# A change to a kernel

A Trainium2 kernel in Tile for eight cores. Each change is traced through the code before it is run; then its result is given, and at the end why.

## The inputs

From the reference program:

~~~python
D_MODEL = 1024
BATCH = 1
SEQ = 512
DEPTH = 1
DEC_BATCH = 1
DEC_SEQ = 1024
PAST_LEN = 128
GRID_W = 64
HEAD_DIM = 64
RMS_EPS = 1e-6
NEG_INF = -1e30
NA_HEADS = 8
NA_WIN_ROWS = 8
NA_WIN_COLS = 16
NA_COL_BLOCK = 16
NA_KEY_COLS = NA_COL_BLOCK + NA_WIN_COLS
DIFF_HEADS = 4
DIFF_Q_BLOCK = 128
DIL_PAIRS = ((128, 1), (512, 4), (2048, 16))
DIL_GROUPS = 3
DIL_HEADS = 4
DIL_Q_BLOCK = 64
A_W = NA_HEADS * HEAD_DIM
B_QK = DIFF_HEADS * 2 * HEAD_DIM
B_W = DIFF_HEADS * 2 * HEAD_DIM
C_QKV = DIL_GROUPS * DIL_HEADS * HEAD_DIM
C_W = DIL_HEADS * HEAD_DIM
N_BRANCH = 3
IN_SPLITS = (A_W, A_W, A_W, A_W, B_QK, B_QK, B_W, B_W, C_QKV, C_QKV, C_QKV, C_W, N_BRANCH * D_MODEL)
IN_WIDTH = 4 * A_W + 2 * B_QK + 2 * B_W + 3 * C_QKV + C_W + N_BRANCH * D_MODEL
kernel_name = 'hybrid_natten_diff_dilated_encoder'
_drawn_inputs = setup_float32
def setup_float32(seed: int = 0) -> dict:
    key = jax.random.key(0)
    ks = jax.random.split(key, 13)
    f32 = jnp.float32
    nrm = lambda k_, shape: jax.random.normal(k_, shape, dtype=f32)
    return {
        'x_prompt': nrm(ks[0], (BATCH, SEQ, D_MODEL)),
        'x_sample': nrm(ks[1], (DEC_BATCH, DEC_SEQ, D_MODEL)),
        'g_norm': 1.0 + 0.05 * nrm(ks[2], (DEPTH, D_MODEL)),
        'w_in': nrm(ks[3], (DEPTH, D_MODEL, IN_WIDTH)) * D_MODEL ** -0.5,
        'b_gate': 0.1 * nrm(ks[4], (DEPTH, N_BRANCH, D_MODEL)),
        'rpb': 0.1 * nrm(ks[5], (DEPTH, NA_HEADS, 2 * NA_WIN_ROWS - 1, 2 * NA_WIN_COLS - 1)),
        'lam_qk': 0.1 * nrm(ks[6], (DEPTH, 4, HEAD_DIM)),
        'g_diff': 1.0 + 0.05 * nrm(ks[7], (DEPTH, 2 * HEAD_DIM)),
        'w_br_a': nrm(ks[8], (DEPTH, A_W, D_MODEL)) * A_W ** -0.5,
        'w_br_b': nrm(ks[9], (DEPTH, B_W, D_MODEL)) * B_W ** -0.5,
        'w_br_c': nrm(ks[10], (DEPTH, C_W, D_MODEL)) * C_W ** -0.5,
        'w_out': nrm(ks[11], (DEPTH, D_MODEL, D_MODEL)) * D_MODEL ** -0.5,
        'g_final': 1.0 + 0.05 * nrm(ks[12], (D_MODEL,)),
    }
def setup_float32(seed=0):
    import zlib
    import numpy as np
    out = dict(_drawn_inputs(seed))
    spreads = {}
    factors = {'b_gate': 5.637, 'rpb': 8.0, 'g_diff': 4.317}
    for name, (base, spread) in spreads.items():
        noise = np.random.default_rng([zlib.crc32(name.encode()), seed]).standard_normal(out[name].shape)
        drawn = base * np.exp(spread * noise) if base else spread * noise
        out[name] = __import__('jax').numpy.asarray(drawn.astype(out[name].dtype))
    for name, factor in factors.items():
        out[name] = (out[name] * factor).astype(out[name].dtype)
    return out
def setup_inputs():
    return {k: jnp.asarray(v).astype(jnp.bfloat16) for k, v in setup_float32(0).items()}
~~~

## The kernel

This version passes the check below.

~~~python
import numpy as np
import ml_dtypes
import concourse.bass as bass
from concourse import mybir
from concourse.libnrt import PhysicalAddress
from concourse.replica_groups import get_dma_mask_from_physical, logical_to_physical_core_id
BF = mybir.dt.bfloat16
F32 = mybir.dt.float32
F16 = mybir.dt.float16
AF = mybir.ActivationFunctionType
ALU = mybir.AluOpType
AX = mybir.AxisListType
GROUP = [list(range(8))]
NEG = -1e30
LAM_INIT = 0.2
EPS = 1e-6
def input_shard_spec():
    ax = ("core_a", "core_b", "hbm")
    return {"x_prompt": (None, ax, None), "x_sample": (None, ax, None)}
def _slopes(n):
    return 2.0 ** (-8.0 * np.arange(1, n + 1) / n)
def _table_b():
    out = np.zeros((8, 128, 1792), np.float16)
    a = np.arange(128)[:, None]
    f = np.arange(1792)[None, :]
    for c in range(8):
        out[c] = -_slopes(4)[c // 2] * np.abs(2 * a + (c % 2) - (f - 768))
    return out
def _table_c():
    out = np.zeros((8, 128, 1152), np.float32)
    a = np.arange(128)[:, None]
    sl = _slopes(12)
    for c in range(8):
        h, par = c // 2, c % 2
        d = np.arange(512)[None, :] - 128 - (2 * a + par)
        out[c, :, 0:512] = np.where(np.abs(d) <= 64, -np.float32(sl[h]) * np.abs(d), NEG)
        d = np.arange(384)[None, :] - 128 - a
        out[c, :, 512:896] = np.where(np.abs(d) <= 64, -np.float32(sl[4 + h]) * 4 * np.abs(d), NEG)
        kk = np.arange(128)[None, :]
        for o, m in ((896, 2), (1024, 4)):
            d = kk // m - a // m
            out[c, :, o:o + 128] = np.where(kk % m == a % m, -np.float32(sl[8 + h]) * 16 * np.abs(d), NEG)
    return out
A_KINDS = ((0, 0, 8, 16), (0, 12, 0, 16), (8, 12, 4, 16))
A_NK = (256, 384, 384)
A_OFF = (0, 256, 640)
def _mask_a():
    out = np.zeros((128, 3, 1024), np.float32)
    for kind in range(3):
        rows = 8 if kind == 0 else 16
        q0 = 8 if kind == 2 else 0
        k0 = 4 if kind == 2 else 0
        nr = A_NK[kind] // 32
        for ci, (cb, ks) in enumerate(((0, 0), (1, 8), (3, 32))):
            for r in range(8):
                qr = q0 + r
                rs = min(max(qr - 4, 0), rows - 8)
                for c in range(16):
                    qc = cb * 16 + c
                    qs = min(max(qc - 8, 0), 48)
                    kr = (k0 + np.arange(nr))[:, None]
                    kc = (ks + np.arange(32))[None, :]
                    ok = (kr >= rs) & (kr < rs + 8) & (kc >= qs) & (kc < qs + 16)
                    out[r * 16 + c, ci, A_OFF[kind]:A_OFF[kind] + nr * 32] = np.where(ok, 0.0, NEG).reshape(-1)
    return out.astype(ml_dtypes.bfloat16)
def _sel_a():
    out = np.zeros((128, 8, 128), np.float32)
    for cb, ks in enumerate((0, 8, 24, 32)):
        for b2 in range(2):
            for rr in range(2):
                for j in range(32):
                    out[64 * rr + ks + j, cb * 2 + b2, 32 * (2 * b2 + rr) + j] = 1.0
    return out.astype(ml_dtypes.bfloat16)
C_QA, C_K0, C_KA, C_ZA, C_KB, C_QB, C_Q1, C_Q0, C_K1, C_K2, C_ZC, C_Q2, C_ZB, C_VB, C_V0, C_VA, C_V1, C_V2 = (
    0, 64, 128, 192, 256, 384, 512, 576, 640, 704, 768, 832, 896, 1024, 1152, 1216, 1280, 1344)
NW = 1408
def kernel(tc, ins, outs):
    nc = tc.nc
    spool = tc.sbuf_pool(name="const", bufs=1)
    wpool = tc.sbuf_pool(name="work", bufs=2)
    ppool = tc.psum_pool(name="ps", bufs=1)
    dpool = tc.tile_pool(name="dr", bufs=1, space=bass.MemoryType.DRAM)
    with spool as sp, wpool as wp, ppool as pp, dpool as dp:
        _body(tc, nc, ins, outs, sp, wp, pp, dp)
def _body(tc, nc, ins, outs, sp, wp, pp, dp):
    V, S, G, T, Y = nc.vector, nc.scalar, nc.gpsimd, nc.tensor, nc.sync
    load = {"v": 0.0, "s": 0.0}
    def evac(out, in_, n, scale=None, fast=False):
        cv = n * (0.6 if fast else 1.1) + 80
        cs = n * 0.87 + 110
        if load["v"] + cv <= load["s"] + cs:
            load["v"] += cv
            if scale is None:
                return V.tensor_copy(out, in_)
            return V.tensor_scalar_mul(out, in_, scale)
        load["s"] += cs
        if scale is None:
            return S.copy(out, in_)
        return S.activation(out, in_, AF.Copy, scale=scale)
    def mm_ps(shape, name, dt=F32):
        return pp.tile(shape, dt, name=name, tag="mm", bufs=2)
    with tc.block(schedule_with_timeline_sim=True):
        eps = sp.tile([128, 1], F32, name="eps")
        V.memset(eps[:], EPS)
        S.activation(eps[:], eps[:], AF.Square)
        xs = sp.tile([128, 1024], BF, name="xs", tag="xs")
        xp = sp.tile([64, 1024], BF, name="xp", tag="xp")
        Y.dma_start(out=xs[:], in_=ins["x_sample"][0])
        Y.dma_start(out=xp[:], in_=ins["x_prompt"][0])
        gn = sp.tile([128, 8], BF, name="gn")
        S.dma_start(out=gn[:], in_=ins["g_norm"][0].rearrange("(k p) -> p k", p=128))
        ident = sp.tile([128, 128], BF, name="ident")
        idt = nc.inline_tensor(np.eye(128, dtype=ml_dtypes.bfloat16), "idt")
        S.dma_start(out=ident[:], in_=idt[:, :])
        lq = sp.tile([128, 4, 64], BF, name="lq")
        S.dma_start(out=lq[:], in_=ins["lam_qk"][0:1].rearrange("o a b -> o (a b)").to_broadcast([128, 256]).rearrange("p (a b) -> p a b", a=4))
        gd = sp.tile([128, 1], BF, name="gd")
        S.dma_start(out=gd[:], in_=ins["g_diff"][0].rearrange("(p o) -> p o", o=1))
        bg = sp.tile([24, 128], BF, name="bg")
        S.dma_start(out=bg[:], in_=ins["b_gate"][0].rearrange("b (k p) -> (b k) p", p=128))
        tpid = T.partition_id()
        par = T.snap(tpid % 2)
        pid = Y.partition_id()
        hid = Y.snap(pid // 2)
        win = ins["w_in"][0].rearrange("(k p) c -> p k c", p=128)
        w1 = sp.tile([128, 8, 1024], BF, name="w1", tag="big3")
        w2 = sp.tile([128, 8, NW - 1024], BF, name="w2", tag="w2")
        def wc(k, col, n):
            return w1[:, k, col:col + n] if col < 1024 else w2[:, k, col - 1024:col - 1024 + n]
        def ldw(col, off, n, reg, mul):
            Y.dma_start(out=wc(slice(None), col, n), in_=win[:, :, bass.ds(reg * mul + off, n)])
        oc = lambda base, g: base + g * 256
        tabB = sp.tile([128, 1792], F16, name="tabB")
        tb = nc.inline_tensor(_table_b(), "tabB_c")
        ldw(C_QB, 2048, 128, hid, 128)
        ldw(C_KB, 2560, 128, hid, 128)
        tabC = sp.tile([128, 1152], F32, name="tabC")
        tcc_ = nc.inline_tensor(_table_c(), "tabC_c")
        bias = sp.tile([128, 3, 1024], BF, name="biasA")
        selA = sp.tile([128, 8, 128], BF, name="selA", tag="selA")
        gfb = sp.tile([128, 1024], BF, name="gfb")
        gfp = sp.tile([128, 512], BF, name="gfp")
        mhalf = sp.tile([128, 1], F32, name="mhalf")
        V.memset(mhalf[:], -0.5)
        giS = sp.tile([128, 8, 128], BF, name="giS", tag="mTs")
        giP = sp.tile([128, 8, 64], BF, name="giP", tag="mTp")
        hS = sp.tile([128, 8, 1024], BF, name="hS", tag="big1")
        hP = sp.tile([128, 8, 512], BF, name="hP", tag="big2")
        id2 = sp.tile([128, 128], BF, name="id2")
        V.tensor_scalar_mul(id2[:], ident[:], 2.0)
        gnf = sp.tile([128, 8], F32, name="gnf")
        V.tensor_copy(gnf[:], gn[:])
        for (xt, n, gi) in ((xs, 128, giS), (xp, 64, giP)):
            ss = wp.tile([128, 1], F32, name="ss0")
            jk = wp.tile([128, 1024], BF, name="jk")
            if n == 64:
                S.activation(jk[0:n, :], xt[:], AF.Square, scale=1.0 / 32, accum_out=ss[0:n, :])
                V.tensor_scalar_add(ss[0:n, :], ss[0:n, :], EPS)
            else:
                V.tensor_tensor_reduce(out=jk[0:n, :], in0=xt[:], in1=xt[:], op0=ALU.mult, op1=ALU.add, scale=1.0 / 1024, scalar=EPS, accum_out=ss[0:n, :])
            rs = wp.tile([128, 1], F32, name="rs0")
            G.tensor_tensor(rs[0:n, :], ss[0:n, :], mhalf[0:n, :], op=ALU.pow)
            dg = wp.tile([128, 128], BF, name="dg")
            V.tensor_scalar_mul(dg[0:n, 0:n], ident[0:n, 0:n], rs[0:n, :])
            for kh in range(2):
                pt = pp.tile([128, 4, n], F32, name="pt0", tag="T", bufs=2)
                for k in range(4):
                    T.matmul(pt[:, k, :], xt[:, (4 * kh + k) * 128:(4 * kh + k + 1) * 128], dg[0:n, 0:n], start=True, stop=True)
                if kh == 0 or n == 64:
                    V.tensor_tensor(gi[:, 4 * kh:4 * kh + 4, :], pt[:], gnf[:, 4 * kh:4 * kh + 4].unsqueeze(2).to_broadcast([128, 4, n]), op=ALU.mult)
                else:
                    for k in range(4):
                        S.activation(gi[:, 4 + k, :], pt[:, k, :], AF.Copy, scale=gnf[:, 4 + k:5 + k])
        with tc.collective(replica_groups=GROUP, shared_outs=[hS[:], hP[:]], sems=3) as cc:
            for sem, ht, gi, ks in ((cc.sems[0], hS, giS, slice(0, 4)), (cc.sems[1], hS, giS, slice(4, 8)), (cc.sems[2], hP, giP, slice(0, 8))):
                inc = cc.remote_dma_broadcast_einops(ht[:, ks, :], gi[:, ks, :], remote_sem=sem, repeat="R p k t -> S p k (R t)")
                cc.wait_inc(sem, inc, acquire=[ht[:, ks, :]])
        xrs = sp.tile([128, 1024], BF, name="xrs", tag="xs")
        xrp = sp.tile([128, 512], BF, name="xrp", tag="xp")
        for t in (selA[0:1, 0, 0:1], bias[0:1, 0, 0:1], gfb[0:1, 0:1], gfp[0:1, 0:1], gfp[64:65, 0:1], xrs[0:1, 0:1], xrs[64:65, 0:1], xrp[0:1, 0:1], xrp[32:33, 0:1], xrp[64:65, 0:1], xrp[96:97, 0:1]):
            G.tensor_copy(t, hS[0:1, 7, 0:1])
        V.tensor_copy(tabC[0:1, 0:1], hS[0:1, 0, 0:1])
        V.tensor_copy(tabB[0:1, 0:1], hS[0:1, 0, 0:1])
        V.tensor_copy(w2[0:1, 0, 0:384], hS[0:1, 0, 0:384])
        V.tensor_copy(w1[0:1, 0, 0:256], hS[0:1, 0, 0:256])
        V.tensor_copy(w1[0:1, 0, 512:1024], hS[0:1, 0, 0:512])
        Y.dma_start(out=tabB[:], in_=tb[bass.ds(pid, 1), :, :].rearrange("o p f -> (o p) f"))
        ldw(C_VB, 3072, 128, hid, 128)
        ldw(C_V0, oc(5632, 0), 64, hid, 64)
        ldw(C_VA, 1024, 64, pid, 64)
        ldw(C_K1, oc(4864, 1), 64, hid, 64)
        ldw(C_K2, oc(4864, 2), 64, hid, 64)
        ldw(C_ZC, 6400, 64, hid, 64)
        ldw(C_Q2, oc(4096, 2), 64, hid, 64)
        ldw(C_Q1, oc(4096, 1), 64, hid, 64)
        ldw(C_Q0, oc(4096, 0), 64, hid, 64)
        ldw(C_V1, oc(5632, 1), 64, hid, 64)
        ldw(C_V2, oc(5632, 2), 64, hid, 64)
        Y.dma_start(out=tabC[:], in_=tcc_[bass.ds(pid, 1), :, :].rearrange("o p f -> (o p) f"))
        ldw(C_ZB, 3584, 128, hid, 128)
        ldw(C_QA, 0, 64, pid, 64)
        ldw(C_K0, oc(4864, 0), 64, hid, 64)
        ldw(C_KA, 512, 64, pid, 64)
        ldw(C_ZA, 1536, 64, pid, 64)
        mk = nc.inline_tensor(_mask_a(), "maskA_c")
        def tables_c():
            Y.dma_start(out=selA[:], in_=sA[:, :, :])
            Y.dma_start(out=bias[:], in_=mk[:, :, :])
        def tables():
            for r in range(8):
                G.dma_start(out=ub[r * 16:(r + 1) * 16, :, :], in_=band[:, :, 7 - r:23 - r, :].rearrange("p c a b -> p c (a b)"))
            for kind in range(3):
                n = A_NK[kind]
                o = 0 if kind == 2 else 128
                bv = bias[:, :, A_OFF[kind]:A_OFF[kind] + n]
                G.tensor_tensor(bv, bv, ub[:, :, o:o + n], op=ALU.add)
        ub = sp.tile([128, 3, 512], BF, name="ub", tag="recvs")
        sA = nc.inline_tensor(_sel_a(), "selA_c")
        band = sp.tile([16, 3, 23, 32], BF, name="band", tag="tg")
        def band_build():
            z = wp.tile([1, 640], BF, name="z640", bufs=1)
            V.memset(z[:], 0.0)
            rpd = dp.tile([1, 640], BF, name="rpd")
            S.dma_start(out=rpd[:], in_=z[:])
            flip = wp.tile([16, 16], BF, name="flip", bufs=1)
            fl = nc.inline_tensor(np.eye(16, dtype=ml_dtypes.bfloat16)[::-1].copy(), "flip_c")
            S.dma_start(out=flip[:], in_=fl[:, :])
            apid = S.partition_id()
            S.dma_start(out=rpd[:, 64:529], in_=ins["rpb"][0, bass.ds(apid, 1), :, :].rearrange("o a b -> o (a b)"))
            br = wp.tile([16, 15, 48], BF, name="br", bufs=1)
            S.dma_start(out=br[:], in_=bass.AP(tensor=rpd[:].tensor, offset=rpd[:].offset + 64 - 16, ap=[[1, 16], [31, 15], [1, 48]]))
            V.memset(band[:], 0.0)
            for lo, hi in ((0, 10), (10, 15)):
                pf = mm_ps([128, 480], "pfl")
                n = (hi - lo) * 48
                T.matmul(pf[0:16, 0:n], flip[:], br[:, lo:hi, :].rearrange("p a b -> p (a b)"), start=True, stop=True)
                pv = pf[0:16, 0:n].rearrange("p (a b) -> p a b", b=48)
                for ci in range(3):
                    V.tensor_copy(band[:, ci, 4 + lo:4 + hi, :], pv[:, :, 16 - 8 * ci:48 - 8 * ci])
        lprod = sp.tile([128, 2, 64], F32, name="lprod")
        lsum = sp.tile([128, 2], F32, name="lsum")
        V.tensor_tensor(lprod[:], lq[:, 0:4:2, :], lq[:, 1:4:2, :], op=ALU.mult)
        V.tensor_reduce(lsum[:], lprod[:], axis=AX.X, op=ALU.add)
        lexp = sp.tile([128, 2], F32, name="lexp")
        S.activation(lexp[:], lsum[:], AF.Exp)
        nlam = sp.tile([128, 1], F32, name="nlam")
        V.tensor_tensor(nlam[:], lexp[:, 1:2], lexp[:, 0:1], op=ALU.subtract)
        V.tensor_scalar_add(nlam[:], nlam[:], -LAM_INIT)
        gdf = sp.tile([128, 1], F32, name="gdf")
        V.tensor_scalar_mul(gdf[:], gd[:], 0.5 * (1.0 - LAM_INIT))
        bgf = sp.tile([128, 24], F32, name="bgf")
        pbg = pp.tile([128, 24], BF, name="pbg", tag="T", bufs=2)
        T.transpose(pbg[:], bg[:], ident[0:24, 0:24])
        V.tensor_scalar_mul(bgf[:], pbg[:], 0.5)
        sqk = sp.tile([128, 1], F32, name="sqk")
        V.memset(sqk[0:64, :], 0.125)
        V.memset(sqk[64:128, :], 1.0)
        class Seq:
            pass
        seqs = []
        for nm in ("s", "p"):
            q = Seq()
            q.nm = nm
            q.L = 1024 if nm == "s" else 512
            q.h = hS if nm == "s" else hP
            q.per = q.L // 8
            q.own = q.L // 2
            q.nb = q.own // 128
            q.rows = q.L // 64
            seqs.append(q)
        def h_all(q, k, t0, n):
            return q.h[:, k, t0:t0 + n]
        def h_own(q, k, a0, n):
            return q.h[:].rearrange("p k (a two) -> p k a two", two=2)[:, k, a0:a0 + n, bass.ds(par, 1)]
        def silu(out, ps, n, p0, p1):
            th = wp.tile([128, 512], F32, name="th")
            S.activation(th[p0:p1, 0:n], ps, AF.Tanh, scale=0.5)
            V.scalar_tensor_tensor(out, th[p0:p1, 0:n], 1.0, ps, op0=ALU.add, op1=ALU.mult)
            load["v"] += n * 1.1 + 80
            load["s"] += n * 0.87 + 110
        def project(q):
            nm = q.nm
            L, own = q.L, q.own
            pack = sp.tile([128, 8 * L], BF, name="pack" + nm, tag="pack" + nm)
            pad = sp.tile([128, 4 * own], BF, name="pad" + nm)
            at = [0]
            def take(n):
                at[0] += n
                return pack[:, at[0] - n:at[0]]
            q.qak0, q.kb, q.zz = take(L), take(L), take(L)
            q.k12 = take(own)
            lo0 = at[0]
            q.qb1, q.q2p, q.q0p = take(own), take(own), take(own)
            q.zb = take(own)
            q.qb0, q.ka, q.q1p = pad[:, 0:own], pad[:, own:3 * own], pad[:, 3 * own:4 * own]
            for z in (pad[64:128, 0:own], pack[0:64, lo0:lo0 + own], pad[64:128, own:4 * own], pack[0:64, lo0 + own:lo0 + 3 * own]):
                G.tensor_copy(z[0:1, 0:1], giS[0:1, 7, 0:1])
                G.memset(z, 0.0)
            q.vb0 = take(2 * L).rearrange("p (b f) -> p b f", f=256)
            q.va = sp.tile([128, L], BF, name="va" + nm)[:].rearrange("p (g c f) -> p g c f", c=4, f=64)
            def t_all(col, fn):
                for t0 in range(0, q.L, 512):
                    ps = mm_ps([128, 512], "pj")
                    for k in range(8):
                        T.matmul(ps[:], wc(k, col, 128), h_all(q, k, t0, 512), start=(k == 0), stop=(k == 7))
                    fn(ps, t0, 512)
            def t_own(col, fn):
                n = q.own
                ps = mm_ps([128, 512], "pj")
                for k in range(8):
                    T.matmul(ps[:, 0:n], wc(k, col, 128), h_own(q, k, 0, n), start=(k == 0), stop=(k == 7))
                fn(ps, 0, n)
            def f_kaza(ps, t0, n):
                evac(q.ka[0:64, t0:t0 + n], ps[0:64, 0:n], n)
                silu(q.zz[64:128, t0:t0 + n], ps[64:128, 0:n], n, 64, 128)
            def f_zcq2(ps, t0, n):
                silu(q.zz[0:64, 0:n], ps[0:64, 0:n], n, 0, 64)
                evac(q.q2p[64:128, 0:n], ps[64:128, 0:n], n, 0.125)
            def f_qb(ps, t0, n):
                evac(q.qb0[0:64, 0:n], ps[0:64, 0:n], n, 0.125)
                evac(q.qb1[64:128, 0:n], ps[64:128, 0:n], n, 0.125)
            def f_q10(ps, t0, n):
                evac(q.q1p[0:64, 0:n], ps[0:64, 0:n], n, 0.125)
                evac(q.q0p[64:128, 0:n], ps[64:128, 0:n], n, 0.125)
            nb1 = q.own // 256
            q.nb1 = nb1
            q.v1 = sp.tile([128, 2 * nb1, 64], BF, name="v1" + nm)
            nu = q.own // 128
            q.nu = nu
            q.v2 = sp.tile([128, nu, 64], BF, name="v2" + nm)
            def proj_c12():
                t_own(C_K1, lambda ps, t0, n: evac(q.k12[:], ps[:, 0:n], n))
                t_own(C_ZC, f_zcq2)
                t_own(C_Q1, f_q10)
                vt = wp.tile([128, 512], BF, name="vt", tag="hn", bufs=2)
                t_own(C_V1, lambda ps, t0, n: evac(vt[:, 0:n], ps[:, 0:n], n))
                pt = pp.tile([128, 2 * nb1 + nu, 128], BF, name="ptv", tag="T", bufs=2)
                for c in range(2):
                    for b in range(nb1):
                        T.transpose(pt[:, c * nb1 + b, :], vt[:, 0:q.own].rearrange("p (m two) -> p m two", two=2)[:, b * 128:(b + 1) * 128, c], ident[:])
                for u in range(nu):
                    T.transpose(pt[:, 2 * nb1 + u, :], vt[:, 0:q.own].rearrange("p (n u) -> p n u", u=nu)[:, :, u], ident[:])
                evac(q.v1[:], pt[:, 0:2 * nb1, 0:64], 128 * nb1, fast=True)
                evac(q.v2[:], pt[:, 2 * nb1:, 64:128], 64 * nu, fast=True)
            def proj_qak0():
                t_all(C_QA, lambda ps, t0, n: evac(q.qak0[:].rearrange("p (b r c) -> p r b c", b=4, c=16)[:, t0 // 64:t0 // 64 + 8],
                                                   ps[:].rearrange("p (r b c) -> p r b c", b=4, c=16), n, sqk[:]))
            def proj_v():
                for b in range(q.L // 128):
                    ps = mm_ps([128, 256], "pv")
                    for k in range(8):
                        T.matmul(ps[:], h_all(q, k, b * 128, 128), wc(k, C_VB, 256), start=(k == 0), stop=(k == 7))
                    evac(q.vb0[:, b, :], ps[:], 256)
            def proj_qb():
                t_own(C_QB, f_qb)
                t_all(C_KB, lambda ps, t0, n: evac(q.kb[:, t0:t0 + n], ps[:, 0:n], n))
            def proj_zb():
                t_own(C_ZB, lambda ps, t0, n: silu(q.zb[:], ps[:, 0:n], n, 0, 128))
            def proj_a():
                t_all(C_KA, f_kaza)
                ng = q.rows // 4
                for cb in range(4):
                    ps = mm_ps([128, ng, 64], "pv")
                    for b2 in range(2):
                        T.matmul(ps[:], selA[:, cb * 2 + b2, :], q.vb0[:, b2::2, 192:256], start=(b2 == 0), stop=(b2 == 1))
                    evac(q.va[:, :, cb, :], ps[:], 64 * ng)
            q.proj_c12, q.proj_qak0, q.proj_v, q.proj_qb, q.proj_zb, q.proj_a = proj_c12, proj_qak0, proj_v, proj_qb, proj_zb, proj_a
        def softmax(ps, n, tab, m_out, l_out):
            s = wp.tile([128, 1024], F32, name="s", bufs=3)
            V.tensor_tensor_reduce(out=s[:, 0:n], in0=ps, in1=tab, op0=ALU.add, op1=ALU.max, scale=1.0, scalar=-3e38, accum_out=m_out)
            load["v"] += n * 1.05 + 130
            nmx = wp.tile([128, 1], F32, name="nmx", bufs=4)
            V.tensor_scalar_mul(nmx[:], m_out, -1.0)
            P = wp.tile([128, 1024], BF, name="P", bufs=3)
            S.activation(P[:, 0:n], s[:, 0:n], AF.Exp, bias=nmx[:], accum_out=l_out)
            load["s"] += n * 0.87 + 230
            return P
        def transp(P, n):
            nch = n // 128
            pt = pp.tile([128, 8, 128], BF, name="pt", tag="T", bufs=2)
            for j in range(nch):
                T.transpose(pt[:, j, :], P[:, j * 128:(j + 1) * 128], ident[:])
            PT = wp.tile([128, 8, 128], BF, name="PT", bufs=2)
            evac(PT[:, 0:nch, :], pt[:, 0:nch, :], n, fast=True)
            return PT
        def stages(q):
            q.hw = q.own // 8
            q.stage = sp.tile([128, 8, 3 * q.hw], BF, name="stage" + q.nm)
            q.recv = sp.tile([128, 8, 3 * q.hw], BF, name="recv" + q.nm, tag="recv" + q.nm)
            G.tensor_copy(q.stage[0:1, 0, 2 * q.hw:2 * q.hw + 1], giS[0:1, 7, 0:1])
            G.memset(q.stage[0:64, :, 2 * q.hw:3 * q.hw], 0.0)
        def unit(dst, ql, kr, n, tab, vs):
            ps = pp.tile([128, 512], F32, name="sc", tag="S", bufs=3)
            T.matmul(ps[:, 0:n], ql, kr, start=True, stop=True)
            P = softmax(ps[:, 0:n], n, tab, dst[:, 64:65], dst[:, 65:66])
            PT = transp(P, n)
            o = pp.tile([128, 64], F32, name="o", tag="O", bufs=1)
            for j in range(n // 128):
                T.matmul(o[:], PT[:, j, :], vs[j], start=(j == 0), stop=(j == n // 128 - 1))
            evac(dst[:, 0:64], o[:], 64)
        def attend_c12(q):
            nm = q.nm
            q.og = sp.tile([128, 3, q.nb, 66], F32, name="og" + nm)
            o1 = sp.tile([128, 2 * q.nb1, 66], F32, name="o1" + nm)
            o2 = sp.tile([128, q.nu, 66], F32, name="o2" + nm)
            for c in range(2):
                qv = q.q1p.rearrange("p (m two) -> p m two", two=2)[:, :, c]
                kv = q.k12.rearrange("p (m two) -> p m two", two=2)[:, :, c]
                n = q.own // 2
                for b in range(q.nb1):
                    c0 = 512 + 128 - 128 * b
                    unit(o1[:, c * q.nb1 + b, :], qv[:, b * 128:(b + 1) * 128], kv, n, tabC[:, c0:c0 + n],
                         [q.v1[:, c * q.nb1 + j, :] for j in range(q.nb1)])
            t2 = 896 if nm == "s" else 1024
            for u in range(q.nu):
                uv = lambda t: t.rearrange("p (n u) -> p n u", u=q.nu)[:, :, u]
                unit(o2[:, u, :], uv(q.q2p), uv(q.k12), 128, tabC[:, t2:t2 + 128], [q.v2[:, u, :]])
            d1 = dp.tile([q.own, 66], F32, name="d1" + nm)
            d2 = dp.tile([q.own, 66], F32, name="d2" + nm)
            for c in range(2):
                Y.dma_start(out=d1[:].rearrange("(b p two) f -> two p b f", two=2, p=128)[c], in_=o1[:, c * q.nb1:(c + 1) * q.nb1, :])
            Y.dma_start(out=d2[:].rearrange("(n u) f -> n u f", u=q.nu), in_=o2[:])
            Y.dma_start(out=q.og[:, 1, :, :], in_=d1[:].rearrange("(b p) f -> p b f", p=128))
            Y.dma_start(out=q.og[:, 2, :, :], in_=d2[:].rearrange("(b p) f -> p b f", p=128))
        def attend_c0(q):
            for i in range(q.nb):
                lo, hi = max(0, 256 * i - 128), min(q.L, 256 * i + 384)
                c0 = lo - (256 * i - 128)
                unit(q.og[:, 0, i, :], q.q0p[:, i * 128:(i + 1) * 128], q.qak0.rearrange("p (b r c) -> p r b c", b=4, c=16)[:, lo // 64:hi // 64], hi - lo, tabC[:, c0:c0 + hi - lo],
                     [q.vb0[:, j, 128:192] for j in range(lo // 128, hi // 128)])
        def merge_c(q):
            nm, nb, og = q.nm, q.nb, q.og
            M = wp.tile([128, 4], F32, name="cM")
            V.tensor_reduce(M[:, 0:nb], og[:, :, :, 64].rearrange("p g b -> p b g"), axis=AX.X, op=ALU.max)
            d = wp.tile([128, 3, 4], F32, name="cd")
            for g in range(3):
                V.tensor_tensor(d[:, g, 0:nb], og[:, g, :, 64], M[:, 0:nb], op=ALU.subtract)
            e = wp.tile([128, 3, 4], F32, name="ce")
            S.activation(e[:, :, 0:nb], d[:, :, 0:nb], AF.Exp)
            el = wp.tile([128, 3, 4], F32, name="cel")
            V.tensor_tensor(el[:, :, 0:nb], e[:, :, 0:nb], og[:, :, :, 65], op=ALU.mult)
            den = wp.tile([128, 4], F32, name="cden")
            V.tensor_reduce(den[:, 0:nb], el[:, :, 0:nb].rearrange("p g b -> p b g"), axis=AX.X, op=ALU.add)
            V.reciprocal(den[:, 0:nb], den[:, 0:nb])
            V.tensor_scalar_mul(den[:, 0:nb], den[:, 0:nb], 0.5)
            y = wp.tile([128, 4, 64], F32, name="cy")
            t = wp.tile([128, 4, 64], F32, name="ct")
            yb = sp.tile([128, nb, 128], BF, name="cyb" + nm)
            G.memset(yb[:, :, 64:128], 0.0)
            for g in range(3):
                V.tensor_tensor(e[:, g, 0:nb], e[:, g, 0:nb], den[:, 0:nb], op=ALU.mult)
                V.tensor_tensor((y if g == 0 else t)[:, 0:nb, :], og[:, g, :, 0:64], e[:, g, 0:nb].unsqueeze(2).to_broadcast([128, nb, 64]), op=ALU.mult)
                if g:
                    V.tensor_tensor((y if g == 1 else yb)[:, 0:nb, 0:64], y[:, 0:nb, :], t[:, 0:nb, :], op=ALU.add)
            load["v"] += 2500
            pt = pp.tile([128, 4, 128], BF, name="ptc", tag="T", bufs=2)
            for i in range(nb):
                T.transpose(pt[:, i, :], yb[:, i, :], ident[:])
            V.tensor_tensor(q.stage[0:64, :, q.hw:2 * q.hw], pt[0:64, 0:nb, :].rearrange("p b (s a) -> p (b s) a", a=q.hw),
                            q.zz[0:64, 0:q.own].rearrange("p (s a) -> p s a", a=q.hw), op=ALU.mult)
        yas = [sp.tile([128, 128], BF, name="ya%d" % i) for i in range(2)]
        yat = [0]
        for y in yas:
            G.memset(y[:, 0:64], 0.0)
        def attend_a(q):
            for kind, q0, k0 in (((1, 0, 0), (2, 8, 4)) if q.nm == "s" else ((0, 0, 0),)):
                n = A_NK[kind]
                nr = n // 32
                for cb in range(4):
                    ks = (0, 8, 24, 32)[cb]
                    ci = (0, 1, 1, 2)[cb]
                    ps = pp.tile([128, 512], F32, name="sc", tag="S", bufs=3)
                    ql = q.qak0[:, cb * q.rows * 16 + q0 * 16:cb * q.rows * 16 + q0 * 16 + 128]
                    kr = q.ka.rearrange("p (r c) -> p r c", c=64)[:, k0:k0 + nr, ks:ks + 32]
                    T.matmul(ps[:, 0:n], ql, kr, start=True, stop=True)
                    st = wp.tile([128, 4], F32, name="sta", bufs=4)
                    P = softmax(ps[:, 0:n], n, bias[:, ci, A_OFF[kind]:A_OFF[kind] + n], st[:, 0:1], st[:, 1:2])
                    PT = transp(P, n)
                    V.reciprocal(st[:, 2:3], st[:, 1:2])
                    V.tensor_scalar_mul(st[:, 2:3], st[:, 2:3], 0.5)
                    o = pp.tile([128, 64], F32, name="o", tag="O", bufs=1)
                    for j in range(n // 128):
                        T.matmul(o[:], PT[:, j, :], q.va[:, k0 // 4 + j, cb, :], start=(j == 0), stop=(j == n // 128 - 1))
                    y = yas[yat[0] % 2]
                    yat[0] += 1
                    evac(y[:, 64:128], o[:], 64, st[:, 2:3])
                    pt = pp.tile([128, 128], BF, name="pta", tag="T", bufs=2)
                    T.transpose(pt[:], y[:], ident[:])
                    zin = q.zz[64:128, :].rearrange("p (r c) -> p r c", c=64)[:, q0:q0 + 8, cb * 16:cb * 16 + 16]
                    hw = q.hw
                    if q.nm == "s":
                        dst = q.stage[64:128, q0 // 2:q0 // 2 + 4, hw:3 * hw].rearrange("p s (w c) -> p s w c", c=64)[:, :, :, cb * 16:cb * 16 + 16]
                        V.tensor_tensor(dst, pt[64:128, :].rearrange("p (s w c) -> p s w c", w=2, c=16), zin.rearrange("p (s w) c -> p s w c", w=2), op=ALU.mult)
                    else:
                        dst = q.stage[64:128, :, hw + cb * 16:hw + cb * 16 + 16]
                        V.tensor_tensor(dst, pt[64:128, :].rearrange("p (s c) -> p s c", c=16), zin, op=ALU.mult)
                    load["v"] += 500
        def attend_b(q, before_gate):
            L = q.L
            before_gate()
            for i in range(q.nb):
                st = wp.tile([128, 16], F32, name="stb", bufs=3)
                ss = []
                pss = {}
                for hf in range(L // 512):
                    for m in range(2):
                        ps = pp.tile([128, 512], F32, name="sc", tag="S", bufs=3)
                        pss[m, hf] = ps
                        T.matmul(ps[:], (q.qb0, q.qb1)[m][:, i * 128:(i + 1) * 128], q.kb[:, hf * 512:hf * 512 + 512], start=True, stop=True)
                        if hf == 0:
                            ss.append(wp.tile([128, 1024], F32, name="s", bufs=3))
                        f0 = 768 - 256 * i + hf * 512
                        V.tensor_tensor_reduce(out=ss[m][:, hf * 512:hf * 512 + 512], in0=ps[:], in1=tabB[:, f0:f0 + 512], op0=ALU.add, op1=ALU.max,
                                               scale=1.0, scalar=(-3e38 if hf == 0 else st[:, m:m + 1]), accum_out=st[:, m + 2 * hf:m + 2 * hf + 1])
                        load["v"] += 680
                mo = 2 * (L // 512 - 1)
                V.tensor_scalar_mul(st[:, 4:6], st[:, mo:mo + 2], -1.0)
                Ps = []
                for m in range(2):
                    P = wp.tile([128, 1024], BF, name="P", bufs=3)
                    S.activation(P[:, 0:L], ss[m][:, 0:L], AF.Exp, bias=st[:, 4 + m:5 + m], accum_out=st[:, 6 + m:7 + m])
                    load["s"] += L * 0.87 + 230
                    Ps.append(P)
                V.reciprocal(st[:, 8:10], st[:, 6:8])
                V.scalar_tensor_tensor(st[:, 10:11], st[:, 6:7], nlam[:], st[:, 9:10], op0=ALU.mult, op1=ALU.mult)
                W = wp.tile([128, 1024], BF, name="W", bufs=2)
                V.scalar_tensor_tensor(W[:, 0:L], Ps[1][:, 0:L], st[:, 10:11], Ps[0][:, 0:L], op0=ALU.mult, op1=ALU.add)
                load["v"] += L * 1.1 + 400
                PT = transp(W, L)
                o = pp.tile([128, 128], F32, name="ob", tag="O", bufs=1)
                for j in range(L // 128):
                    T.matmul(o[:], PT[:, j, :], q.vb0[:, j, 0:128], start=(j == 0), stop=(j == L // 128 - 1))
                sq = wp.tile([128, 128], F32, name="sq")
                V.tensor_scalar_mul(st[:, 14:15], st[:, 8:9], 128 ** -0.5)
                S.activation(sq[:], o[:], AF.Square, scale=st[:, 14:15], accum_out=st[:, 11:12])
                V.tensor_scalar_add(st[:, 12:13], st[:, 11:12], EPS)
                G.tensor_tensor(st[:, 12:13], st[:, 12:13], mhalf[:], op=ALU.pow)
                V.tensor_tensor(st[:, 13:14], st[:, 12:13], st[:, 8:9], op=ALU.mult)
                y = wp.tile([128, 128], BF, name="yb")
                evac(y[:], o[:], 128, st[:, 13:14])
                pt = pp.tile([128, 128], BF, name="ptb", tag="T", bufs=2)
                T.transpose(pt[:], y[:], ident[:])
                nd = 128 // q.hw
                V.scalar_tensor_tensor(q.stage[:, i * nd:(i + 1) * nd, 0:q.hw], pt[:].rearrange("p (s a) -> p s a", a=q.hw), gdf[:],
                                       q.zb[:, i * 128:(i + 1) * 128].rearrange("p (s a) -> p s a", a=q.hw), op0=ALU.mult, op1=ALU.mult)
        def exchange(q):
            with tc.collective(replica_groups=GROUP, shared_outs=[q.recv[:]], sems=1) as cc:
                (r,) = cc.sems
                inc = cc.remote_dma_broadcast_einops(q.recv[:], q.stage[:], remote_sem=r, rearrange="R p S f -> S p R f")
                cc.wait_inc(r, inc, acquire=[q.recv[:]])
            hw = q.hw
            q.a2 = sp.tile([128, 4, 2 * hw], BF, name="a2" + q.nm)
            q.c2 = sp.tile([128, 4, hw], BF, name="c2" + q.nm)
            for e in range(2):
                half = slice(64 * e, 64 * e + 64)
                Y.dma_start(out=q.a2[half, :, :], in_=q.recv[64:128, e::2, hw:3 * hw])
                Y.dma_start(out=q.c2[half, :, :], in_=q.recv[0:64, 4 * e:4 * e + 4, hw:2 * hw])
        gall = sp.tile([128, 8, 192], BF, name="gall")
        tg = sp.tile([128, 24, 192], BF, name="tg", tag="tg")
        def gates():
            V.tensor_copy(gall[:, :, 0:128].rearrange("p k (two a) -> p k a two", two=2), giS[:].rearrange("p k (a two) -> p k a two", two=2))
            V.tensor_copy(gall[:, :, 128:192].rearrange("p k (two a) -> p k a two", two=2), giP[:].rearrange("p k (a two) -> p k a two", two=2))
            wgx = sp.tile([128, 4, 8, 256], BF, name="wgx", tag="big1")
            for c in range(24):
                ps = mm_ps([128, 192], "pg")
                if c % 2 == 0:
                    if 6 <= c < 14:
                        wg = wgx[:, c // 2 - 3]
                    else:
                        wg = wp.tile([128, 8, 256], BF, name="wg", bufs=3)
                    if c < 6:
                        G.tensor_copy(wg[0:1, 0, 0:1], qs.kb[0:1, 0:1])
                    Y.dma_start(out=wg[:], in_=win[:, :, 6656 + c * 128:6656 + c * 128 + 256])
                for k in range(8):
                    T.matmul(ps[:], wg[:, k, (c % 2) * 128:(c % 2) * 128 + 128], gall[:, k, :], start=(k == 0), stop=(k == 7))
                S.activation(tg[:, c, :], ps[:], AF.Tanh, bias=bgf[:, c:c + 1], scale=0.5)
        def branches(q, wa, wb):
            hw = q.hw
            n = 2 * hw
            g0 = 0 if q.nm == "s" else 128
            per = 4
            mT = q.mT = sp.tile([128, 8, n], BF, name="mT" + q.nm, tag="mT" + q.nm)
            for grp in range(8 // per):
                pa = pp.tile([128, per, n], F32, name="pa", tag="S", bufs=3)
                pc = pp.tile([128, per, n], F32, name="pc", tag="S", bufs=3)
                pb = pp.tile([128, per, n], F32, name="pb", tag="S", bufs=3)
                for jj in range(per):
                    d = (grp * per + jj) * 128
                    for r in range(4):
                        T.matmul(pa[:, jj, :], wa[:, r, d:d + 128], q.a2[:, r, :].rearrange("p (a two) -> p two a", two=2), start=(r == 0), stop=(r == 3))
                    for r in range(2):
                        T.matmul(pc[:, jj, :], wa[:, 4 + r, d:d + 128], q.c2[:, 2 * r:2 * r + 2, :], start=(r == 0), stop=(r == 1))
                for jj in range(per):
                    d = (grp * per + jj) * 128
                    for h in range(4):
                        T.matmul(pb[:, jj, :], wb[:, h, d:d + 128], q.recv[:, 2 * h:2 * h + 2, 0:hw], start=(h == 0), stop=(h == 3))
                ms = []
                for bi, pz in enumerate((pa, pb, pc)):
                    mt = wp.tile([128, per, n], BF, name="mg%d" % bi)
                    V.scalar_tensor_tensor(mt[:], tg[:, bi * 8 + grp * per:bi * 8 + grp * per + per, g0:g0 + n], 1.0, pz[:], op0=ALU.add, op1=ALU.mult)
                    ms.append(mt)
                V.tensor_tensor(ms[0][:], ms[0][:], ms[1][:], op=ALU.add)
                V.tensor_tensor(mT[:, grp * per:(grp + 1) * per, :], ms[0][:], ms[2][:], op=ALU.add)
        def output(q, wo, gfb, xrs, xrp):
            n = 2 * q.hw
            mT = q.mT
            ssf = wp.tile([128, 4], F32, name="ssf")
            jk = wp.tile([128, 1024], BF, name="jk")
            xg = wp.tile([128, 1024], F32, name="s", bufs=3)
            cs = (slice(0, 512), slice(512, 1024))
            def square(hf, ps):
                S.activation(jk[0:n, cs[hf]], ps, AF.Square, scale=1.0 / 32, accum_out=ssf[0:n, hf:hf + 1])
            def rstd():
                V.scalar_tensor_tensor(ssf[0:n, 2:3], ssf[0:n, 0:1], 4 * EPS, ssf[0:n, 1:2], op0=ALU.add, op1=ALU.add)
                G.tensor_tensor(ssf[0:n, 3:4], ssf[0:n, 2:3], mhalf[0:n, :], op=ALU.pow)
            if q.nm == "s":
                fo = sp.tile([128, 1024], BF, name="fos", tag="selA")
                for hf in range(2):
                    ps = mm_ps([128, 512], "pw")
                    T.matmul(ps[:], id2[:], xrs[:, cs[hf]], start=True, stop=False)
                    for k in range(8):
                        T.matmul(ps[:], mT[:, k, :], wo[:, k, cs[hf]], start=False, stop=(k == 7))
                    square(hf, ps[:])
                    V.tensor_tensor(xg[:, cs[hf]], ps[:], gfb[:, cs[hf]], op=ALU.mult)
                rstd()
                V.tensor_scalar_mul(fo[:, cs[0]], xg[:, cs[0]], ssf[:, 3:4])
                S.activation(fo[:, cs[1]], xg[:, cs[1]], AF.Copy, scale=ssf[:, 3:4])
            else:
                fo = sp.tile([128, 512], BF, name="fop", tag="recvs")
                pw = mm_ps([128, 512], "pw")
                pz = [pw[64 * hf:64 * hf + 64, :] for hf in range(2)]
                for hf in range(2):
                    T.matmul(pz[hf], id2[:, 64 * hf:64 * hf + 64], xrp[:], start=True, stop=False)
                for k in range(8):
                    for hf in range(2):
                        T.matmul(pz[hf], mT[:, k, :], wo[:, k, cs[hf]], start=False, stop=(k == 7))
                S.activation(jk[:, cs[0]], pw[:], AF.Square, scale=1.0 / 32, accum_out=ssf[:, 0:1])
                for hf in range(2):
                    V.tensor_copy(ssf[64 * hf:64 * hf + 64, 1:2], ssf[64 - 64 * hf:128 - 64 * hf, 0:1])
                V.scalar_tensor_tensor(ssf[:, 2:3], ssf[:, 0:1], 4 * EPS, ssf[:, 1:2], op0=ALU.add, op1=ALU.add)
                G.tensor_tensor(ssf[:, 3:4], ssf[:, 2:3], mhalf[:], op=ALU.pow)
                V.scalar_tensor_tensor(fo[:], pw[:], ssf[:, 3:4], gfp[:], op0=ALU.mult, op1=ALU.mult)
            return fo
        def deliver():
            evs = sp.tile([128, 8, 1024], BF, name="evs", tag="big1")
            evp = sp.tile([128, 8, 512], BF, name="evp", tag="packp")
            with tc.collective(replica_groups=GROUP, shared_outs=[evs[:], evp[:]], sems=4) as cc:
                for q in (qs, qp):
                    fo = fos if q is qs else output(q, *big[2:])
                    if q is qs:
                        parts = [(lambda r, c=c: evs[:, r, c], fo[:, c], sem) for c, sem in ((slice(0, 512), cc.sems[0]), (slice(512, 1024), cc.sems[1]))]
                    else:
                        parts = [(lambda r, h=h: evp[h, r, :], fo[h, :], sem) for h, sem in ((slice(0, 64), cc.sems[2]), (slice(64, 128), cc.sems[3]))]
                    for arm in tc.SwitchCoreId([mybir.EngineType.Pool]):
                        rank = arm.logical % 8
                        phys = [logical_to_physical_core_id(arm.logical - rank + c, arm.node_id_4) for c in range(8)]
                        to = PhysicalAddress.from_phys(phys[0], node_id=arm.node_id_4)
                        masks = [get_dma_mask_from_physical(p, phys[0]) for p in phys]
                        arrive = sum(bin(m).count("1") for m in masks[1:])
                        for ev, src, sem in parts:
                            if rank:
                                cc.remote_dma(ev(rank), src, remote_sem=sem, pid=to.pnc, routing_id=to.rid, dma_engine_mask=masks[rank])
                        if rank == 0:
                            if q is qs:
                                cc.wait_entry_barrier(synchronizes=[])
                            for ev, src, sem in parts:
                                cc.wait_inc(sem, arrive, acquire=[ev(slice(1, 8))])
                    with tc.If(pid == 0):
                        if q is qs:
                            out = outs[1][0].rearrange("(r a two) d -> two a r d", r=8, two=2)
                            for two in range(2):
                                Y.dma_start(out=out[two][:, 0, :], in_=fo[two * 64:(two + 1) * 64, :])
                            for c in (slice(0, 512), slice(512, 1024)):
                                for two in range(2):
                                    Y.dma_start(out=out[two][:, 1:8, c], in_=evs[two * 64:(two + 1) * 64, 1:8, c])
                        else:
                            out = outs[0][0].rearrange("(r a two) (hf d) -> hf two a r d", r=8, two=2, hf=2)
                            for hf in range(2):
                                for two in range(2):
                                    o = 64 * hf + two * 32
                                    Y.dma_start(out=out[hf, two][:, 0, :], in_=fo[o:o + 32, :])
                            for hf in range(2):
                                for two in range(2):
                                    o = 64 * hf + two * 32
                                    Y.dma_start(out=out[hf, two][:, 1:8, :], in_=evp[o:o + 32, 1:8, :])
        def big_weights():
            wa = sp.tile([128, 6, 1024], BF, name="wa", tag="big3")
            Y.dma_start(out=wa[:, 0:4, :], in_=ins["w_br_a"][0].rearrange("(k p) c -> p k c", p=128))
            for e in range(2):
                Y.dma_start(out=wa[64 * e:64 * e + 64, 4:6, :], in_=ins["w_br_c"][0, 128 * e:128 * e + 128, :].rearrange("(k p) c -> p k c", p=64))
            wb = sp.tile([128, 4, 1024], BF, name="wb", tag="big2")
            Y.dma_start(out=wb[:], in_=ins["w_br_b"][0].rearrange("(k p) c -> p k c", p=128))
            wo = sp.tile([128, 8, 1024], BF, name="wo", tag="packs")
            V.tensor_copy(wo[0:1, 0, 0:1], tg[0:1, 6, 0:1])
            Y.dma_start(out=wo[:], in_=ins["w_out"][0].rearrange("(k p) c -> p k c", p=128))
            Y.dma_start(out=gfb[:], in_=ins["g_final"].rearrange("(o d) -> o d", o=1).to_broadcast([128, 1024]))
            for hf in range(2):
                Y.dma_start(out=gfp[64 * hf:64 * hf + 64, :], in_=ins["g_final"][hf * 512:hf * 512 + 512].rearrange("(o d) -> o d", o=1).to_broadcast([64, 512]))
            src = ins["x_sample"][0].rearrange("(a two) d -> two a d", two=2)
            for two in range(2):
                Y.dma_start(out=xrs[two * 64:two * 64 + 64, :], in_=src[two])
            src = ins["x_prompt"][0].rearrange("(a two) (hf d) -> hf two a d", two=2, hf=2)
            for hf in range(2):
                for two in range(2):
                    Y.dma_start(out=xrp[64 * hf + two * 32:64 * hf + two * 32 + 32, :], in_=src[hf, two])
            return wa, wb, wo, gfb, xrs, xrp
        qs, qp = seqs
        stages(qs)
        stages(qp)
        project(qs)
        project(qp)
        qs.proj_qb()
        tables_c()
        band_build()
        tables()
        qs.proj_v()
        attend_b(qs, qs.proj_zb)
        qs.proj_c12()
        attend_c12(qs)
        qs.proj_qak0()
        attend_c0(qs)
        qs.proj_a()
        attend_a(qs)
        merge_c(qs)
        exchange(qs)
        qp.proj_c12()
        attend_c12(qp)
        qp.proj_qb()
        qp.proj_v()
        attend_b(qp, qp.proj_zb)
        qp.proj_qak0()
        attend_c0(qp)
        qp.proj_a()
        attend_a(qp)
        merge_c(qp)
        exchange(qp)
        gates()
        big = big_weights()
        branches(qs, *big[0:2])
        fos = output(qs, *big[2:])
        branches(qp, *big[0:2])
    deliver()
~~~

## The check

Each version is built for the chip and then run in the instruction-level simulator with its race detector on. The run must end, and the outputs must be finite and agree with the reference within bounds. A version can fail by a data race, a semaphore race, a deadlock, NaN or inf, wrong values, a read of memory that it has not written, or a refusal by the build. The simulator fills memory that was never written with NaN and refuses most reads of bytes that still belong to an earlier tile. Tile gives a tile its slot at its first write; tiles of one tag take their slots in the order in which the code first writes them, while other ready work may be reordered; a deadlock over slots is found when the kernel is built.

## Change 1, to the kernel above

~~~diff
--- before.py
+++ after.py
@@ -139,7 +139,6 @@
         bias = sp.tile([128, 3, 1024], BF, name="biasA")
         selA = sp.tile([128, 8, 128], BF, name="selA", tag="selA")
         gfb = sp.tile([128, 1024], BF, name="gfb")
-        gfp = sp.tile([128, 512], BF, name="gfp")
         mhalf = sp.tile([128, 1], F32, name="mhalf")
         V.memset(mhalf[:], -0.5)
         giS = sp.tile([128, 8, 128], BF, name="giS", tag="mTs")
@@ -177,7 +176,7 @@
                 cc.wait_inc(sem, inc, acquire=[ht[:, ks, :]])
         xrs = sp.tile([128, 1024], BF, name="xrs", tag="xs")
         xrp = sp.tile([128, 512], BF, name="xrp", tag="xp")
-        for t in (selA[0:1, 0, 0:1], bias[0:1, 0, 0:1], gfb[0:1, 0:1], gfp[0:1, 0:1], gfp[64:65, 0:1], xrs[0:1, 0:1], xrs[64:65, 0:1], xrp[0:1, 0:1], xrp[32:33, 0:1], xrp[64:65, 0:1], xrp[96:97, 0:1]):
+        for t in (selA[0:1, 0, 0:1], bias[0:1, 0, 0:1], gfb[0:1, 0:1], xrs[0:1, 0:1], xrs[64:65, 0:1], xrp[0:1, 0:1], xrp[32:33, 0:1], xrp[64:65, 0:1], xrp[96:97, 0:1]):
             G.tensor_copy(t, hS[0:1, 7, 0:1])
         V.tensor_copy(tabC[0:1, 0:1], hS[0:1, 0, 0:1])
         V.tensor_copy(tabB[0:1, 0:1], hS[0:1, 0, 0:1])
@@ -601,7 +600,7 @@
                     ms.append(mt)
                 V.tensor_tensor(ms[0][:], ms[0][:], ms[1][:], op=ALU.add)
                 V.tensor_tensor(mT[:, grp * per:(grp + 1) * per, :], ms[0][:], ms[2][:], op=ALU.add)
-        def output(q, wo, gfb, xrs, xrp):
+        def output(q, wo, gfb, gfp, xrs, xrp):
             n = 2 * q.hw
             mT = q.mT
             ssf = wp.tile([128, 4], F32, name="ssf")
@@ -694,6 +693,7 @@
             V.tensor_copy(wo[0:1, 0, 0:1], tg[0:1, 6, 0:1])
             Y.dma_start(out=wo[:], in_=ins["w_out"][0].rearrange("(k p) c -> p k c", p=128))
             Y.dma_start(out=gfb[:], in_=ins["g_final"].rearrange("(o d) -> o d", o=1).to_broadcast([128, 1024]))
+            gfp = sp.tile([128, 512], BF, name="gfp", tag="w2")
             for hf in range(2):
                 Y.dma_start(out=gfp[64 * hf:64 * hf + 64, :], in_=ins["g_final"][hf * 512:hf * 512 + 512].rearrange("(o d) -> o d", o=1).to_broadcast([64, 512]))
             src = ins["x_sample"][0].rearrange("(a two) d -> two a d", two=2)
@@ -703,7 +703,7 @@
             for hf in range(2):
                 for two in range(2):
                     Y.dma_start(out=xrp[64 * hf + two * 32:64 * hf + two * 32 + 32, :], in_=src[hf, two])
-            return wa, wb, wo, gfb, xrs, xrp
+            return wa, wb, wo, gfb, gfp, xrs, xrp
         qs, qp = seqs
         stages(qs)
         stages(qp)
@@ -725,13 +725,13 @@
         exchange(qs)
         qp.proj_c12()
         attend_c12(qp)
-        qp.proj_qb()
-        qp.proj_v()
-        attend_b(qp, qp.proj_zb)
         qp.proj_qak0()
         attend_c0(qp)
         qp.proj_a()
         attend_a(qp)
+        qp.proj_qb()
+        qp.proj_v()
+        attend_b(qp, qp.proj_zb)
         merge_c(qp)
         exchange(qp)
         gates()
~~~

### Trace

1. The diff, hunk by hunk.
 - Hunk 1 removes the early `gfp` tile, which had its own slot (512 bf16, 1024 B per partition).
 - Hunk 2 drops the two priming copies into `gfp`.
 - Hunk 3 gives `output` a parameter `gfp` between `gfb` and `xrs`.
 - Hunk 4 allocates `gfp` inside `big_weights` under tag `w2`, shared with `w2` ([128, 8, 384] BF).
 - Hunk 5 extends the returned tuple with `gfp`.
 - Hunk 6 moves `qp.proj_qb()`, `qp.proj_v()` and `attend_b(qp, ...)` behind `attend_a(qp)`. This touches `qp.qb0`, `qp.qb1`, `qp.kb`, `qp.vb0`, `qp.zb`, `qp.stage`, and the tags `mm`, `S`, `T`, `O`, `s`, `P`.

2. Names. Does `*big[2:]` still match `output`? `big` is now `(wa, wb, wo, gfb, gfp, xrs, xrp)`, so `big[2:]` has five entries in the order of `def output(q, wo, gfb, gfp, xrs, xrp)`. `branches` still takes `big[0:2]`. Both calls, `fos = output(qs, *big[2:])` and the one in `deliver`, fit. Closed.

3. Slot `w2`. Its size is 8·384·2 = 6144 B, and `gfp` needs 1024 B, so space only shrinks. The first write of `gfp` is `Y.dma_start(out=gfp[64 * hf:64 * hf + 64, :], ...)`, and it must wait for the last reader of `w2`. Those readers are the `wc(k, col, ...)` matmuls with col ≥ 1024. The last is now in the moved `qp.proj_v()` (`C_VB`, columns 1024 to 1279), since `C_V1` at 1280 is read in `proj_c12`. All are traced before `big_weights`, and none needs anything that follows `gfp`. No slot cycle arises.

4. Contents of `gfp`. Trip hf=0 writes partitions 0–63 with `g_final[0:512]`; hf=1 writes 64–127 with `g_final[512:1024]`. The only reader is `V.scalar_tensor_tensor(fo[:], pw[:], ssf[:, 3:4], gfp[:], ...)` in the prompt branch. Both halves are complete under that tile. The removed priming copies only delayed the DMA; the `w2` release now does so.

5. The moved block: who writes what `attend_c0(qp)` reads? `q.q0p` comes from `f_q10` in `proj_c12`, which ran. `q.qak0` comes from `proj_qak0`, which stands just before it. `tabC` is loaded early. `q.og` is created in `attend_c12`. The values operand is `[q.vb0[:, j, 128:192] for j in range(lo // 128, hi // 128)]`.

6. Who writes `qp.vb0`? The only write is `evac(q.vb0[:, b, :], ps[:], 256)` in `proj_v`. The new order is `proj_c12`, `attend_c12`, `proj_qak0`, `attend_c0`, `proj_a`, `attend_a`, `proj_qb`, `proj_v`. So for qp the write is traced after the read.

7. By hand, L=512 gives own=256 and nb=2. Trip i=0 has lo=0, hi=384, so j=0,1,2. Trip i=1 has lo=128, hi=512, so j=1,2,3. The first value matmul, `T.matmul(o[:], PT[:, j, :], vs[j], ...)`, takes `vb0[:, 0, 128:192]` as its moving operand. The tracer turns the later `evac` into a write after that read, so the dependency holds the write back and cannot bring it forward.

8. Could another write have filled those bytes? `vb0` is `take(2 * L)`, elements 2944 to 3967 … check: 3·512 + 256 + 3·256 + 256 = 2816, so `vb0` is 2816 to 3839 of `pack`, which is 8·512 = 4096 wide. The memsets on `pack` cover `lo0` = 1792 up to 1792 + 3·256 = 2560, partitions 0–63 only. They stop below 2816. `qs.vb0` lies in `packs`, a different tag, and the later tile of tag `packp`, `evp`, is first written in `deliver`. The bytes were never written.

9. `proj_a` repeats the fault. `T.matmul(ps[:], selA[:, cb * 2 + b2, :], q.vb0[:, b2::2, 192:256], ...)` reads all four blocks before `proj_v`. NaN times the zeros of `selA` is still NaN, so `q.va` would be spoilt as well.

10. The rest of the move. `attend_b(qp)` follows `proj_qb` and `proj_v`, with `proj_zb` called inside it. It writes `stage[:, ..., 0:hw]`, while `attend_a` and `merge_c` write columns from hw on; `exchange` follows them all. `merge_c(qp)` needs `og` and `zz`, both written by then. The move has no other harm.

11. Weighing. The `gfp` retagging holds. The read of `qp.vb0` in `attend_c0(qp)` before its only write is certain on every schedule. It meets memory that holds only the NaN fill. NaN in the outputs is its consequence; the fault itself, met first, is a read of never-written SBUF. Forecast: failure by that read at the first value matmul of `attend_c0(qp)`.

Verdict before the run: it reads memory that it has not written, or goes out of bounds (chance of passing: 2 in 100).

### Result

The version read memory that it had not written, or went out of bounds.

~~~text
concourse.bass_interp.WorkerFailure: Worker process crashed during simulation: 1 (exit code 1), 2 (exit code 1), 3 (exit code 1), 4 (exit code 1), 5 (exit code 1), 6 (exit code 1), 7 (exit code 1), 8 (exit code 1)
Worker 1 raised RuntimeError: Attempt to read data for sbuf tensor packp_278 (id: 60) accessed memory that's uninitialized
(The other workers' errors are in this exception's `raised`, and on stderr.)
~~~

## Trying a fix

Steps 6 to 8 found this fault: `packp_278` is the prompt's `pack` tile, and `qp.vb0` in it is read before `qp.proj_v()` writes it. That call must precede `attend_c0(qp)`, which also serves the read in `qp.proj_a()` that step 9 found.

~~~diff
--- before.py
+++ after.py
@@ -726,4 +726,5 @@
         qp.proj_c12()
         attend_c12(qp)
+        qp.proj_v()
         qp.proj_qak0()
         attend_c0(qp)
@@ -731,5 +732,4 @@
         attend_a(qp)
         qp.proj_qb()
-        qp.proj_v()
         attend_b(qp, qp.proj_zb)
         merge_c(qp)
~~~

All four blocks of `qp.vb0` are now written before `attend_c0(qp)`, `qp.proj_a()` and `attend_b` read them, and `attend_b` stays behind `attend_a`. `qp.proj_v()` needs only `hP`, `w1` and `w2`, all ready. No tile is added and the `mm` order has no cycle. The remaining risk is the untested `gfp` in slot `w2`, whose DMA must wait for the last `w2` matmul, traced well before it; that looks sound. Chance of passing: 93 in 100.

The patched version passed the check.

The pass confirms the cure: `qp.proj_v()` now precedes its readers. Only that call gives up its move behind `attend_a(qp)`; the rest of the change stays, though no run tested the `gfp` hunks alone, and the patched version was not run on a chip. One correction to the forecast, "needs only `hP`, `w1` and `w2`": columns 1024 to 1279 lie in `w2`, so `w1` is not read.

## Why change 1 failed

The rule comes from the code and from how Tile orders accesses: a read must be traced after its writer, because a write traced later waits for the read and is never brought forward. Before the change, `qp.proj_v()` stood ahead of `attend_c0(qp)` and `qp.proj_a()`, and that order alone protected both reads.

A chip would be harmed: those matmuls would multiply stale SBUF bytes instead of the projected values.

The trace in hindsight. The forecast of the failure was right, and steps 6 to 8 decided it. The message names a tile and no instruction, so that `attend_c0(qp)` was the reader reported stays likely; `qp.proj_a()` reads the same unwritten tile.

The patched version keeps `gfp` under tag `w2`, so its pass bears out, for the check and in that combination, what steps 2 to 4 say of names, slot and contents.

To carry over. When a block of calls is moved within a Tile kernel, list every buffer slice its calls write and look for readers in the calls it now follows; here one projection fed `attend_b`, `attend_c0` and, by way of `q.va`, `attend_a` through different columns of `vb0`.
